# A change to a kernel

A Trainium2 kernel in Tile. Each change is traced through the code before it is run; then its result is given, and at the end why.

## The inputs

From the reference program:

~~~python
D_MODEL = 1024
BATCH = 1
SEQ = 2048
DEPTH = 1
LRU_WIDTH = D_MODEL
LRU_BLOCKS = 16
LRU_BLOCK_W = LRU_WIDTH // LRU_BLOCKS
LRU_C = 8.0
CONV_K = 4
SSD_HEAD_DIM = 64
SSD_INNER = D_MODEL
SSD_HEADS = SSD_INNER // SSD_HEAD_DIM
SSD_GROUPS = 2
SSD_HPG = SSD_HEADS // SSD_GROUPS
SSD_STATE = 128
SSD_CHUNK = 128
MIX_WIDTH = LRU_WIDTH + SSD_INNER
SPLITS = (LRU_WIDTH, LRU_WIDTH, SSD_INNER, SSD_INNER,
          SSD_GROUPS * SSD_STATE, SSD_GROUPS * SSD_STATE, SSD_HEADS)
IN_COLS = sum(SPLITS)
SSD_CONV_CH = SSD_INNER + 2 * SSD_GROUPS * SSD_STATE
D_FF = -(-8 * D_MODEL // (3 * 256)) * 256
EPS = 1e-6
kernel_name = "hymba_style_rglru_ssd_hybrid"
_drawn_inputs = setup_inputs
def setup_inputs(seed: int = 0) -> dict:
    key = jax.random.key(seed)
    ks = jax.random.split(key, 24)
    f32 = jnp.float32
    L = DEPTH
    def nrm(k, shape, scale):
        return jax.random.normal(k, shape, f32) * scale
    def gain(k, shape):
        return 1.0 + 0.05 * jax.random.normal(k, shape, f32)
    x = jax.random.normal(ks[0], (BATCH, SEQ, D_MODEL), f32)
    a_init = jax.random.uniform(ks[9], (L, LRU_WIDTH), f32, 0.9, 0.999)
    s = a_init ** (1.0 / LRU_C)
    lru_lambda = jnp.log(s) - jnp.log1p(-s)
    dt0 = jnp.exp(jax.random.uniform(ks[13], (L, SSD_HEADS), f32, math.log(1e-3), math.log(1e-1)))
    ssd_dt_bias = dt0 + jnp.log(-jnp.expm1(-dt0))
    ssd_a_log = jnp.log(jax.random.uniform(ks[14], (L, SSD_HEADS), f32, 1.0, 16.0))
    return {
        "x": x,
        "pre_mix_norm": gain(ks[1], (L, D_MODEL)),
        "w_in": nrm(ks[2], (L, D_MODEL, IN_COLS), D_MODEL ** -0.5),
        "lru_conv_w": nrm(ks[3], (L, CONV_K, LRU_WIDTH), CONV_K ** -0.5),
        "lru_conv_b": nrm(ks[4], (L, LRU_WIDTH), 0.01),
        "lru_wa": nrm(ks[5], (L, LRU_BLOCKS, LRU_BLOCK_W, LRU_BLOCK_W), LRU_BLOCK_W ** -0.5),
        "lru_ba": nrm(ks[6], (L, LRU_WIDTH), 0.01),
        "lru_wx": nrm(ks[7], (L, LRU_BLOCKS, LRU_BLOCK_W, LRU_BLOCK_W), LRU_BLOCK_W ** -0.5),
        "lru_bx": nrm(ks[8], (L, LRU_WIDTH), 0.01),
        "lru_lambda": lru_lambda,
        "lru_out_norm": gain(ks[10], (L, LRU_WIDTH)),
        "ssd_conv_w": nrm(ks[11], (L, CONV_K, SSD_CONV_CH), CONV_K ** -0.5),
        "ssd_conv_b": nrm(ks[12], (L, SSD_CONV_CH), 0.01),
        "ssd_dt_bias": ssd_dt_bias,
        "ssd_a_log": ssd_a_log,
        "ssd_d": gain(ks[15], (L, SSD_HEADS)),
        "ssd_out_norm": gain(ks[16], (L, SSD_INNER)),
        "w_out": nrm(ks[17], (L, MIX_WIDTH, D_MODEL), MIX_WIDTH ** -0.5),
        "post_mix_norm": gain(ks[18], (L, D_MODEL)),
        "pre_ffn_norm": gain(ks[19], (L, D_MODEL)),
        "w_gate": nrm(ks[20], (L, D_MODEL, D_FF), D_MODEL ** -0.5),
        "w_up": nrm(ks[21], (L, D_MODEL, D_FF), D_MODEL ** -0.5),
        "w_down": nrm(ks[22], (L, D_FF, D_MODEL), D_FF ** -0.5),
        "post_ffn_norm": gain(ks[23], (L, D_MODEL)),
    }
def setup_inputs(seed=0):
    import zlib
    import numpy as np
    out = dict(_drawn_inputs(seed))
    spreads = {}
    factors = {'lru_ba': 8.0, 'lru_bx': 8.0, 'ssd_conv_b': 6.925, 'ssd_d': 5.554}
    for name, (base, spread) in spreads.items():
        noise = np.random.default_rng([zlib.crc32(name.encode()), seed]).standard_normal(out[name].shape)
        drawn = base * np.exp(spread * noise) if base else spread * noise
        out[name] = __import__('jax').numpy.asarray(drawn.astype(out[name].dtype))
    for name, factor in factors.items():
        out[name] = (out[name] * factor).astype(out[name].dtype)
    return out
~~~

## The kernel

This version passes the check below. Parts that the changes do not touch are left out, as marked.

~~~python
from contextlib import ExitStack
import concourse.bass as bass
import concourse.tile as tile
from concourse import mybir
from concourse.masks import make_identity, make_upper_triangular
from concourse._compat import with_exitstack
F32 = mybir.dt.float32
F32R = mybir.dt.float32r
AF = mybir.ActivationFunctionType
ALU = mybir.AluOpType
PSUM = bass.MemoryType.PSUM
DRAM = bass.MemoryType.DRAM
P = 128
T = 2048
D = 1024
KD = D // P
TB = 1024
NB = T // TB
HB = 512
NC = TB // P
NH = 16
FF = 2816
NF = FF // P
EPS = 1e-6
NT4 = 9
HQ = 60
WARM = 24
WS = ((0, 2, 2, 0, 0, 0, 0, 0), (0, 2, 2, 1, 1, 1, 0, 0))
KF = NF // 2
SITES = (1, 1, 0, 1)
T_LX, T_LG, T_Z, T_X, T_B, T_C, T_DT = 0, 8, 16, 24, 32, 34, 36
PK = {}
_o = 0
for _n, _w in (("g_pre", 8), ("lcw", 32), ("lcb", 8), ("ba", 8), ("bx", 8), ("lam", 8), ("lon", 8),
               ("scw", 48), ("scb", 12), ("sd", 8), ("son", 8), ("g_ffn", 8)):
    PK[_n] = (_o, _w)
    _o += _w
NPK = _o
@with_exitstack
def hybrid_layer(ctx: ExitStack, tc: tile.TileContext, x, xT, w_in, w_dt, pack, heads, rows, wa, wx, w_out, w_gu, w_dn, out):
    nc = tc.nc
    v, a, te, g, sy = nc.vector, nc.scalar, nc.tensor, nc.gpsimd, nc.sync
    const = ctx.enter_context(tc.tile_pool(name="const", bufs=1))
    small = ctx.enter_context(tc.tile_pool(name="small", bufs=2))
    rawp = ctx.enter_context(tc.tile_pool(name="rawp", bufs=4))
    splp = ctx.enter_context(tc.tile_pool(name="splp", bufs=4))
    hxs = ctx.enter_context(ExitStack())
    hxp = hxs.enter_context(tc.tile_pool(name="hxp", bufs=32))
    dram = ctx.enter_context(tc.tile_pool(name="dram", bufs=1, space=DRAM))
    g_dr = dram.tile([NC * NB, P, 16, P], F32, name="g_dr")
    x1_dr = dram.tile([T, D], F32, name="x1_dr")
    acc_dr = dram.tile([P, TB], F32, name="acc_dr")
    cs_dr = dram.tile([NB, NH, TB], F32, name="cs_dr")
    h_dr = [[dram.tile([P, 4, HB], F32, name=f"h_dr{b}_{o}") for o in range(7)] for b in range(NB)]
    f_dr = [[dram.tile([P, KF, HB], F32, name=f"f_dr{b}_{o}") for o in range(7)] for b in range(NB)]
    t_dr = [dram.tile([P, KF, HB], F32, name=f"t_dr{o}") for o in range(4)]
    pk = const.tile([P, NPK], F32, name="pk")
    def par(n, i=0, w=None):
        o, full = PK[n]
        return pk[:, o + i:o + i + (w or 1)]
    hd = const.tile([P, 2 * NH], F32, name="hd")
    lam = const.tile([P, 8], F32, name="lam")
    a.dma_start(out=pk, in_=pack)
    ident = const.tile([P, P], F32, name="ident")
    make_identity(nc, ident)
    ones = const.tile([P, P], F32, name="ones")
    v.memset(ones, 1.0)
    warm = const.tile([P, 1], F32, name="warm")
    a.activation(out=warm, in_=ones[:, 0:1], func=AF.Sqrt)
    r12 = const.tile([P, 2, NC * NB], F32, name="r12")
    def rstd_of(ss, out, n, more=EPS):
        s = small.tile([P, 8], F32, name="rs_s")[:, :n]
        y = small.tile([P, 8], F32, name="rs_y")[:, :n]
        t = small.tile([P, 8], F32, name="rs_t")[:, :n]
        vv = small.tile([P, 8], F32, name="rs_v")[:, :n]
        v.tensor_scalar(out=vv, in0=ss, scalar1=1.0 / D, scalar2=more, op0=ALU.mult, op1=ALU.add)
        a.activation(out=s, in_=vv, func=AF.Sqrt)
        v.reciprocal(out=y, in_=s)
        v.tensor_mul(out=t, in0=y, in1=y)
        v.tensor_mul(out=t, in0=t, in1=vv)
        v.tensor_scalar(out=t, in0=t, scalar1=-0.5, scalar2=1.5, op0=ALU.mult, op1=ALU.add)
        v.tensor_mul(out=out, in0=y, in1=t)
    def softplus_small(pool, xin, out, shape):
        t = [pool.tile(shape, F32, name=f"sp{i}") for i in range(4)]
# ... lines 85 to 98 left out
    def rms_of(acc, r):
        ps = pq.tile([P, NC, P], F32, name="pq")
        for c in range(NC):
            te.matmul(ps[:, c, 0:1], lhsT=acc[:, c * P:(c + 1) * P], rhs=ones[:, 0:1], start=True, stop=True)
        st = small.tile([P, NC], F32, name="ss_t")
        v.tensor_copy(out=st, in_=ps[:, :, 0])
        rstd_of(st, r, NC)
    def sumsq(b, j, acc):
        rms_of(acc, r12[:, j, b * NC:(b + 1) * NC])
    def raw_tile():
        return rawp.tile([P, D], F32, name="raw")
    def split(raw, w=D):
        hi = splp.tile([P, D], F32R, name="s_hi")[:, :w]
        lo = splp.tile([P, D], F32R, name="s_lo")[:, :w]
        a.copy(out=hi, in_=raw)
        v.tensor_sub(out=lo, in0=raw, in1=hi.bitcast(F32))
        return hi, lo
    def mm3(o, wh, wl, hi, lo, start, stop):
        te.matmul(o, lhsT=wh, rhs=hi, start=start, stop=False)
        te.matmul(o, lhsT=wh, rhs=lo, start=False, stop=False)
        te.matmul(o, lhsT=wl, rhs=hi, start=False, stop=stop)
    def bc(ap, shape):
        return ap.broadcast_to(shape)
    mp = ctx.enter_context(ExitStack())
    pp = mp.enter_context(tc.tile_pool(name="pp", bufs=2, space=PSUM))
    pq = mp.enter_context(tc.tile_pool(name="pq", bufs=2, space=PSUM))
    def load_xT(tiles, b, hh, k2):
        t0 = b * TB + hh * HB
        sy.dma_start(out=tiles[k2], in_=xT[2 * k2:2 * k2 + 2, :, t0:t0 + HB].rearrange("k p t -> p k t"))
    def spread(r, lo, n, tmp):
        dg = tmp.rearrange("p (c t) -> p c t", t=P)[:, 0:n]
        v.tensor_tensor(out=dg, in0=bc(ident[:, None, :], [P, n, P]), in1=bc(r[:, lo:lo + n, None], [P, n, P]), op=ALU.mult)
        ps = pq.tile([P, TB], F32, name="pq")
        for h in range(n // 4):
            te.matmul(ps[:, h * HB:(h + 1) * HB], lhsT=ones, rhs=tmp[:, h * HB:(h + 1) * HB], start=True, stop=True)
        return ps
    def build_hT(hT, xt, hh, gain=False):
        for k in range(KD):
            z = xt[k // 2][:, k % 2]
            hi = hxp.tile([P, HB], F32R, name="hx")
            lo = hxp.tile([P, HB], F32R, name="hx")
            if gain:
                a.activation(out=hi, in_=z, func=AF.Copy, scale=par("g_pre", k))
                v.scalar_tensor_tensor(out=lo, in0=z, scalar=par("g_pre", k), in1=hi.bitcast(F32),
                                       op0=ALU.mult, op1=ALU.subtract)
            else:
                a.copy(out=hi, in_=z)
                v.tensor_sub(out=lo, in0=z, in1=hi.bitcast(F32))
            hT[k, hh] = (hi, lo)
    def half_product(ps, w, hT, hh, ks=range(KD)):
        wh, wl = w
        o = ps[:, hh * HB:(hh + 1) * HB]
        for k in ks:
            c = slice(k * P, (k + 1) * P)
            if wl is None:
                te.matmul(o, lhsT=wh[:, c], rhs=hT[k, hh][0], start=(k == 0), stop=False)
                te.matmul(o, lhsT=wh[:, c], rhs=hT[k, hh][1], start=False, stop=(k == KD - 1))
            else:
                mm3(o, wh[:, c], wl[:, c], *hT[k, hh], k == 0, k == KD - 1)
    def col_product(ps, w, hT, hook=None):
        for hh in range(2):
            if hh and hook:
                hook()
            half_product(ps, w, hT, hh)
    class Stream:
        def __init__(self, order, load, ahead):
            self.order, self.load, self.ahead = order, load, ahead
            self.ready, self.pos, self.used = {}, 0, 0
        def fill(self, n):
            while self.pos < min(self.used + n, len(self.order)):
                self.ready[self.pos] = self.load(self.order[self.pos])
                self.pos += 1
        def next(self, idx):
            assert self.order[self.used] == idx
            self.fill(1 + self.ahead)
            self.used += 1
            return self.ready.pop(self.used - 1)
    def load_in(idx):
        raw = raw_tile()
        if idx != T_DT:
            sy.dma_start(out=raw, in_=w_in[idx])
            return split(raw)
        sy.dma_start(out=raw[:, 0:2 * NH * KD].rearrange("p (k c) -> p k c", c=2 * NH), in_=w_dt)
        r3 = raw[:, 0:2 * NH * KD].rearrange("p (k c) -> p k c", c=2 * NH)
        hi = splp.tile([P, D], F32R, name="s_hi")
        h3 = hi.rearrange("p (k c) -> p k c", c=P)
        v.memset(h3[:, :, 2 * NH:P].bitcast(F32), 0.0)
        a.copy(out=h3[:, :, 0:2 * NH], in_=r3)
        v.tensor_sub(out=h3[:, :, NH:2 * NH], in0=r3[:, :, NH:2 * NH], in1=h3[:, :, 0:NH].bitcast(F32))
        return hi, None
    tiles = [b * NC + i + 4 * j for b in range(NB) for i in range(4) for j in range(2)]
    def load_g(t):
        res = []
        for j in range(2):
            gr = raw_tile()
            sy.dma_start(out=gr.rearrange("p (k t) -> p k t", t=P), in_=g_dr[t][:, 8 * j:8 * j + 8, :])
            res.append(split(gr))
        return res
    def load_wo(pool, k):
        raw = raw_tile()
        sy.dma_start(out=raw, in_=w_out[k])
        gain = par("lon", k) if k < 8 else par("son", k - 8)
        res = []
        for dd in range(2):
            ds_ = slice(dd * HB, (dd + 1) * HB)
            if k < 8:
                hi, lo = (hxp.tile([P, HB], F32R, name="hx") for _ in range(2))
            else:
                hi, lo = (pool.tile([P, HB], F32R, name="wob", bufs=24 if k < 14 else 8) for _ in range(2))
# ... lines 208 to 212 left out
    def half(gs, j, hook=None):
        ps = (pp, pq)[j].tile([P, D], F32, name=("pp", "pq")[j])
        gh, gl = gs[j]
        for k in range(8):
            c = slice(k * P, (k + 1) * P)
            for dd in range(2):
                mm3(ps[:, dd * HB:(dd + 1) * HB], gh[:, c], gl[:, c], *wo[8 * j + k][dd], k == 0, k == 7)
            if hook:
                hook(k)
        return ps
    wo, gq = [], []
    with ExitStack() as fr:
        fc = fr.enter_context(tc.tile_pool(name="fc", bufs=1, reuse_waits="tile"))
        tl = fr.enter_context(tc.tile_pool(name="tl", bufs=1, reuse_waits="tile"))
        tp = fr.enter_context(tc.tile_pool(name="tp", bufs=1, reuse_waits="tile"))
        tri = fc.tile([P, P], F32, name="tri")
        make_upper_triangular(nc, tri)
        order = [T_DT]
        for gi in range(2):
# ... lines 232 to 237 left out
        def t4(shape=(P, TB)):
            w = 1
            for n in shape[1:]:
                w *= n
            t = tl.tile([P, TB], F32, name="t4", bufs=NT4)[:, :w]
            if len(shape) == 3:
                t = t.rearrange("p (a b) -> p a b", b=shape[2])
            elif len(shape) == 4:
                t = t.rearrange("p (a b c) -> p a b c", b=shape[2], c=shape[3])
            return t
        def wide(name):
            return tp.tile([P, 2, NC, P], F32, name=name, bufs=2)
        def conv(ps, hidx, cw, cb, outname, bufs=2, scaled=False):
            xr = tp.tile([P, TB + 4], F32, name="xr", bufs=2)
            v.tensor_copy(out=xr[:, 0:3], in_=halo[:, hidx, :])
            y = tp.tile([P, TB], F32, name=outname, bufs=bufs)
# ... lines 254 to 263 left out
        def gate_of(ps, func, scaled):
            t = t4()
            if scaled:
                v.tensor_tensor(out=t, in0=ps, in1=rsb, op=ALU.mult)
                ps = t
            a.activation(out=t, in_=ps, func=func)
            return t
        def spill(gt, kt, b):
            a.dma_start(out=g_dr[b * NC:(b + 1) * NC, :, kt, :].rearrange("c p t -> p c t"),
                        in_=gt.rearrange("p (c t) -> p c t", t=P))
        def accum(gt, sq, acc, first):
            if first:
                a.activation(out=acc, in_=gt, func=AF.Square)
            else:
                a.activation(out=sq, in_=gt, func=AF.Square)
                v.tensor_add(out=acc, in0=acc, in1=sq)
        stages = []
        def site(n):
            if stages:
                for _ in range(SITES[n]):
                    if next(stages[0], 1):
                        stages.pop()
                        break
        def lru_proj(b, i, hT, hook=None):
            site(0)
            px = pp.tile([P, TB], F32, name="pp")
            wx = ws.next(T_LX + i)
            if hook:
                pg = pp.tile([P, TB], F32, name="pp")
# ... lines 293 to 304 left out
            else:
                pg = pp.tile([P, TB], F32, name="pp")
# ... lines 307 to 309 left out
        def gates(b, bd):
# ... lines 311 to 319 left out
            for q, z in enumerate(("Bt", "SM")):
                lo = tp.tile([P, 4, 2, P], F32R, name=z, bufs=1)
# ... lines 322 to 325 left out
        def lru_mix(b, i, lx, gl, acc, bdl):
            th = []
            lh, ll = (tl.tile([P, TB], F32R, name="t4", bufs=NT4) for _ in range(2))
# ... lines 329 to 331 left out
            for j in range(2):
                pr = pq.tile([P, TB], F32, name="pq")
# ... lines 334 to 353 left out
            spill(gl, i, b)
            accum(gl, th[0], acc, i == 0)
            if i == 7:
                if b + 1 < NB:
                    yield
                    sumsq(b, 0, acc)
                else:
                    a.dma_start(out=acc_dr, in_=acc)
        def ssd_dt(b, hT, pd=None):
            if pd is None:
                pd = pp.tile([P, TB], F32, name="pp")
                col_product(pd, ws.next(T_DT), hT)
            dr = tp.tile([P, NC, P], F32, name="Bt", bufs=1).rearrange("p c l -> p (c l)")
            a.copy(out=dr, in_=pd)
            return dr
        def ssd_dt2(b, dr):
            pt = pq.tile([P, NC, P], F32, name="pq")
            for c in range(NC):
                te.transpose(pt[:, c, :], dr[:, c * P:(c + 1) * P], ident)
            sh = [P, NC, NH]
            dtx = tp.tile(sh, F32, name="dtx")
            dt = tp.tile(sh, F32, name="dt")
            if b == 0:
                rb = bc(rtok[:, 0, :, None], sh)
                v.tensor_tensor(out=dtx, in0=pt[:, :, NH:2 * NH], in1=rb, op=ALU.mult)
                v.tensor_tensor(out=dt, in0=pt[:, :, 0:NH], in1=rb, op=ALU.mult)
                v.tensor_tensor(out=dtx, in0=dtx, in1=bc(hd[:, None, 0:NH], sh), op=ALU.add)
                v.tensor_tensor(out=dtx, in0=dt, in1=dtx, op=ALU.add)
            else:
                v.tensor_tensor(out=dtx, in0=pt[:, :, NH:2 * NH], in1=bc(hd[:, None, 0:NH], sh), op=ALU.add)
                v.tensor_tensor(out=dtx, in0=pt[:, :, 0:NH], in1=dtx, op=ALU.add)
            softplus_small(tp, dtx, dt, sh)
            v.tensor_tensor(out=dtx, in0=dt, in1=bc(amat[:, None, :], sh), op=ALU.mult)
            return dt, dtx
        def ssd_dt3(b, dt, dta):
            sh = [P, NC, NH]
            fl = "p c h -> p (c h)"
            pc = pq.tile([P, 2, 512], F32, name="pq")
            te.matmul(pc[:, 0, 0:P], lhsT=tri, rhs=dta.rearrange(fl), start=True, stop=True)
            te.matmul(pc[:, 1, 0:P], lhsT=ones, rhs=dta.rearrange(fl), start=True, stop=True)
            pr = pq.tile([P, TB], F32, name="pq")
            for c in range(NC):
                te.matmul(pr[0:NH, c * P:(c + 1) * P], lhsT=dta[:, c, :], rhs=tri, start=True, stop=True)
            cr = tp.tile([P, NC, P], F32, name="Bt", bufs=1).rearrange("p c l -> p (c l)")[0:NH, :]
            v.tensor_copy(out=cr, in_=pr[0:NH, :])
            sy.dma_start(out=cs_dr[b], in_=cr)
            cs = tp.tile(sh, F32, name="cs")
            a.copy(out=cs.rearrange(fl), in_=pc[:, 0, 0:P])
            ed = tp.tile(sh, F32, name="ed")
            v.tensor_tensor(out=ed.rearrange(fl), in0=pc[:, 1, 0:P], in1=cs.rearrange(fl), op=ALU.subtract)
            a.activation(out=ed, in_=ed, func=AF.Exp)
            aet = tp.tile([P, NH, NC], F32, name="aet")
            a.activation(out=aet, in_=pc[:, 1, 0:P].rearrange("p (c h) -> p h c", h=NH), func=AF.Exp)
            return dt, cs, ed, aet
        def ssd_group(b, gi, hT, between, done=None):
            site(0)
            if done:
                pb, pcx = done
            else:
                pb = pp.tile([P, TB], F32, name="pp")
                col_product(pb, ws.next(T_B + gi), hT)
            site(1)
            B = conv(pb, 8 + 8 + gi, lambda k: par("scw", 4 * (8 + gi) + k), par("scb", 8 + gi), "lx", scaled=b == 0)
            a.activation(out=B, in_=B, func=AF.Silu)
            between()
            if not done:
                pcx = pp.tile([P, TB], F32, name="pp")
                col_product(pcx, ws.next(T_C + gi), hT, lambda: site(2))
            site(3)
            C = conv(pcx, 8 + 10 + gi, lambda k: par("scw", 4 * (10 + gi) + k), par("scb", 10 + gi), "Cc", bufs=1, scaled=b == 0)
            a.activation(out=C, in_=C, func=AF.Silu)
            return B, C
        def ssd_group2(B, C):
            pt = pq.tile([P, NC, P], F32, name="pq")
            for c in range(NC):
                te.transpose(pt[:, c, :], B[:, c * P:(c + 1) * P], ident)
            Bt = tp.tile([P, NC, P], F32, name="Bt", bufs=1)
            a.copy(out=Bt, in_=pt)
            psc = pq.tile([P, NC, P], F32, name="pq")
            for c in range(NC):
                s = slice(c * P, (c + 1) * P)
                te.matmul(psc[:, c, :], lhsT=B[:, s], rhs=C[:, s], start=True, stop=True)
            SM = tp.tile([P, NC, P], F32, name="SM", bufs=1)
            v.tensor_tensor(out=SM, in0=psc, in1=bc(tri[:, None, :], [P, NC, P]), op=ALU.mult)
            return C, Bt, SM
        def ssd_proj(b, xi, hT):
            site(0)
            px = pp.tile([P, TB], F32, name="pp")
            col_product(px, ws.next(T_X + xi), hT)
            site(1)
            xc = conv(px, 8 + xi, lambda k: par("scw", 4 * xi + k), par("scb", xi), "lx", scaled=b == 0)
            a.activation(out=xc, in_=xc, func=AF.Silu)
            pz = pp.tile([P, TB], F32, name="pp")
            col_product(pz, ws.next(T_Z + xi), hT, lambda: site(2))
            site(3)
            return xc, gate_of(pz, AF.Silu, b == 0)
        def ssd_mix(b, xi, xc, sz, dts, grp, acc):
            dt, cs, ed, aet = dts
            C, Bt, SM = grp
            h0 = 2 * xi
            L = wide("L")
            for j in range(2):
                sy.dma_start(out=L[:, j].rearrange("p c l -> p (c l)"), in_=cs_dr[b, h0 + j].partition_broadcast(P))
            pt = pq.tile([P, NC, 2, 64], F32, name="pq")
            for c in range(NC):
                te.transpose(pt[:, c].rearrange("p j d -> p (j d)"), xc[:, c * P:(c + 1) * P], ident)
            xd = t4((P, NC, 2, 64))
            v.tensor_tensor(out=xd, in0=pt, in1=bc(dt[:, :, h0:h0 + 2, None], [P, NC, 2, 64]), op=ALU.mult)
            xe = t4((P, NC, 2, 64))
            v.tensor_tensor(out=xe, in0=xd, in1=bc(ed[:, :, h0:h0 + 2, None], [P, NC, 2, 64]), op=ALU.mult)
            er = t4()
            for j in range(2):
                sy.dma_start(out=er[64 * j:64 * j + 64, :], in_=cs_dr[b, h0 + j].partition_broadcast(64))
            a.activation(out=er, in_=er, func=AF.Exp)
            csb = bc(cs.rearrange("p c h -> p h c")[:, h0:h0 + 2, :, None], [P, 2, NC, P])
            v.tensor_tensor(out=L, in0=L, in1=csb, op=ALU.subtract)
            v.tensor_scalar(out=L, in0=L, scalar1=0.0, scalar2=None, op0=ALU.min)
            a.activation(out=L, in_=L, func=AF.Exp)
            yield
            pst = pq.tile([P, NC, P], F32, name="pq")
            for c in range(NC):
                te.matmul(pst[:, c, :], lhsT=Bt[:, c, :], rhs=xe[:, c].rearrange("p j d -> p (j d)"), start=True, stop=True)
            U = t4((P, NC, P))
            for c in range(NC):
                for j in range(2):
                    q = slice(64 * j, 64 * j + 64)
                    v.scalar_tensor_tensor(out=U[:, c, q], in0=(sc[:, xi, q] if c == 0 else U[:, c - 1, q]),
                                           scalar=aet[:, h0 + j, c:c + 1], in1=pst[:, c, q],
                                           op0=ALU.mult, op1=ALU.add)
            v.tensor_tensor(out=L, in0=L, in1=bc(SM[:, None, :, :], [P, 2, NC, P]), op=ALU.mult)
            yield
            po = pq.tile([P, NC, P], F32, name="pq")
            for c in range(NC):
                te.matmul(po[:, c, :], lhsT=(sc[:, xi, :] if c == 0 else U[:, c - 1, :]),
                          rhs=C[:, c * P:(c + 1) * P], start=True, stop=True)
            if b + 1 < NB:
                a.copy(out=sc[:, xi, :], in_=U[:, NC - 1, :])
            v.tensor_tensor(out=er, in0=po.rearrange("p c l -> p (c l)"), in1=er, op=ALU.mult)
            v.scalar_tensor_tensor(out=xc, in0=xc, scalar=par("sd", xi), in1=er, op0=ALU.mult, op1=ALU.add)
            py = pq.tile([P, NC, P], F32, name="pq")
            for c in range(NC):
                for j in range(2):
                    te.matmul(py[64 * j:64 * j + 64, c, :], lhsT=xd[:, c, j, :], rhs=L[:, j, c, :], start=True, stop=True)
            v.tensor_tensor(out=xc, in0=py.rearrange("p c l -> p (c l)"), in1=xc, op=ALU.add)
            v.tensor_mul(out=sz, in0=xc, in1=sz)
            spill(sz, 8 + xi, b)
            accum(sz, xe.rearrange("p c j d -> p (c j d)"), acc, xi == 0)
        def rows_wide():
            return [w.rearrange("p j c l -> p j (c l)")[:, j] for w in (wide("L"), wide("L")) for j in range(2)]
        def wdn_sums(k):
            qs, tt = wide("L").rearrange("p j c l -> p (j c l)"), wide("L").rearrange("p j c l -> p (j c l)")
            for q in range(4):
                sy.dma_start(out=qs[:, q * HB:(q + 1) * HB], in_=w_dn[q, :, k, :])
            b11, b12, b21, b22 = (qs[:, q * HB:(q + 1) * HB] for q in range(4))
            t1, t2, t3, t4_ = (tt[:, q * HB:(q + 1) * HB] for q in range(4))
            v.tensor_sub(out=t1, in0=b12, in1=b11)
            v.tensor_sub(out=t2, in0=b22, in1=t1)
            v.tensor_sub(out=t3, in0=b22, in1=b12)
            v.tensor_sub(out=t4_, in0=b21, in1=t2)
            for o, z in enumerate((t1, t2, t3, t4_)):
                a.dma_start(out=t_dr[o][:, k, :], in_=z)
        def normed(ts, b, hh):
            xt = pairs(ts)
            for k2 in range(4):
                load_xT(xt, b, hh, k2)
            ps = spread(rtok[:, b], 4 * hh, 4, t4())
            for k in range(KD):
                z = xt[k // 2][:, k % 2]
                v.scalar_tensor_tensor(out=z, in0=z, scalar=par("g_pre", k), in1=ps[:, 0:HB], op0=ALU.mult, op1=ALU.mult)
            return xt
        def pairs(ts):
            return [t.rearrange("p (k t) -> p k t", t=HB) for t in ts]
        hT = {}
        rsb = fc.tile([P, TB], F32, name="rsb")
        rtok = fc.tile([P, NB, NC], F32, name="rtok")
        halo = fc.tile([P, 20, 3], F32, name="halo")
        v.memset(halo, 0.0)
        hc = fc.tile([P, 8], F32, name="hc")
        v.memset(hc, 0.0)
        sc = fc.tile([P, 8, P], F32, name="sc")
        v.memset(sc, 0.0)
        warmup = pq.tile([P, TB], F32, name="pq")
        with tc.high_priority(offset=HQ):
            for n in range(WARM):
                te.matmul(warmup[:, n % 8 * P:(n % 8 + 1) * P], lhsT=ones, rhs=ones, start=True, stop=True)
        xa, xb = pairs([t4() for _ in range(4)]), pairs(rows_wide())
        for k2 in range(4):
            load_xT(xa, 0, 0, k2)
            if k2 < 3:
                ws.fill(k2 + 1)
        for k2 in range(4):
            load_xT(xb, 0, 1, k2)
        sy.dma_start(out=hd, in_=heads.partition_broadcast(P))
        sy.dma_start(out=lam, in_=pack[:, PK["lam"][0]:PK["lam"][0] + 8])
        acc = tl.tile([P, TB], F32, name="acc", bufs=1)
        firsts = [pp.tile([P, TB], F32, name="pp"), pp.tile([P, TB], F32, name="pp"), pq.tile([P, TB], F32, name="pq")]
        w3 = [ws.ready.pop(n) for n in range(3)]
        ws.used = 3
        for hh, xt in enumerate((xa, xb)):
            build_hT(hT, xt, hh, True)
            for k in range(KD):
                for ps, w in zip(firsts, w3):
                    half_product(ps, w, hT, hh, [k])
            ah = acc[:, hh * HB:(hh + 1) * HB]
            for k2 in range(4):
                sq = tp.tile([P, TB], F32, name="lx", bufs=2)
                a.activation(out=sq, in_=xt[k2].rearrange("p k t -> p (k t)"), func=AF.Square)
                if k2 == 0:
                    v.tensor_add(out=ah, in0=sq[:, 0:HB], in1=sq[:, HB:])
                else:
                    v.tensor_add(out=ah, in0=ah, in1=sq[:, 0:HB])
                    v.tensor_add(out=ah, in0=ah, in1=sq[:, HB:])
        rms_of(acc, rtok[:, 0])
        a.copy(out=rsb, in_=spread(rtok[:, 0], 0, NC, t4()))
        ss = small.tile([P, 8], F32, name="h_ss")
        for hh in range(2):
            for i, xr in enumerate([t4() for _ in range(4)]):
                r0 = TB + hh * HB + i * P
                sy.dma_start(out=xr, in_=x[r0:r0 + P, :])
                a.activation(out=xr, in_=xr, func=AF.Square, accum_out=ss[:, 4 * hh + i:4 * hh + i + 1])
        rstd_of(ss, rtok[:, 1], NC)
        amat = fc.tile([P, NH], F32, name="amat")
        a.activation(out=amat, in_=hd[:, NH:2 * NH], func=AF.Exp)
        v.tensor_scalar(out=amat, in0=amat, scalar1=-1.0, scalar2=None, op0=ALU.mult)
        wk = 0
        for b in range(NB):
            dr = ssd_dt(b, hT, None if b else firsts[0])
            acc = None
            for gi in range(2):
                dtq = []
                def between():
                    if gi == 0:
                        dtq.extend(ssd_dt2(b, dr))
                BC = ssd_group(b, gi, hT, between, None if b or gi else firsts[1:])
                if gi == 0:
                    dts = ssd_dt3(b, *dtq)
                    acc = tl.tile([P, TB], F32, name="acc", bufs=1)
                grp = ssd_group2(*BC)
                for i in range(4):
                    xs = ssd_proj(b, 4 * gi + i, hT)
                    stages.append(ssd_mix(b, 4 * gi + i, *xs, dts, grp, acc))
            if b == 0:
                bd = fc.tile([P, 8, 2, P], F32R, name="bd")
                hb = fc.tile([P, 16], F32, name="hb")
                v.tensor_scalar(out=hb, in0=par("ba", 0, 16), scalar1=0.5, scalar2=None, op0=ALU.mult)
                c2 = fc.tile([P, 8], F32, name="c2")
                nl = fc.tile([P, 8], F32, name="nl")
# ... lines 601 to 604 left out
            for i in range(8):
                hook = None
                if i == 7:
                    if b + 1 < NB:
                        def hook():
                            with tc.high_priority(offset=HQ):
                                build_hT(nhT, xa, 0)
                    else:
                        def hook():
                            wo.extend(load_wo(None, k) for k in range(4))
                if b + 1 < NB and i == 4:
                    xa = normed(rows_wide(), b + 1, 0)
                if b + 1 < NB and i == 6:
                    xb = [tp.tile([P, TB], F32, name="Cc", bufs=1), t4(), raw_tile()]
                    xb.append(tp.tile([P, NC, P], F32, name="Bt", bufs=1).rearrange("p c l -> p (c l)"))
                    xb = normed(xb, b + 1, 1)
                if b + 1 == NB and i == 7:
                    gq.append(load_g(tiles[0]))
                if b + 1 < NB and i == 7:
                    ws.fill(4)
                xs = lru_proj(b, i, hT, hook)
                if i == 7:
                    if b + 1 < NB:
                        with tc.high_priority(offset=HQ):
                            build_hT(nhT, xb, 1)
# ... lines 630 to 632 left out
                if i == 0:
                    bdl = gates(b, bd)
                    sumsq(b, 1, acc)
                    acc = tl.tile([P, TB], F32, name="acc", bufs=1)
                for _ in range(WS[b][i]):
                    wdn_sums(wk)
                    wk += 1
                stages.append(lru_mix(b, i, *xs, acc, bdl))
            hT = nhT
            if b + 1 == NB:
                firsts = {n: half(gq[n], 0) for n in range(2)}
                while stages:
                    site(3)
    def build_op(b, o, halloc, ralloc=raw_tile):
        res = []
        for j in range(2):
            r = ralloc().rearrange("p (k c) -> p k c", c=HB)
            sy.dma_start(out=r, in_=h_dr[b][o][:, 2 * j:2 * j + 2, :])
            for k in range(2):
                hi, lo = halloc(), halloc()
                a.copy(out=hi, in_=r[:, k])
                v.tensor_sub(out=lo, in0=r[:, k], in1=hi.bitcast(F32))
                res.append((hi, lo))
        return res
    def load_gu(f, salloc, halloc, lalloc):
        rg, ru = raw_tile(), raw_tile()
        sy.dma_start(out=rg, in_=w_gu[f])
        sy.dma_start(out=ru, in_=w_gu[NF + f])
        A1 = split(rg)
        S = salloc()
# ... lines 663 to 669 left out
        a.copy(out=h22, in_=ru[:, HB:])
# ... lines 671 to 676 left out
    def hx_tile():
        return hxp.tile([P, HB], F32R, name="hx")
    with ExitStack() as orr:
        oc = orr.enter_context(tc.tile_pool(name="oc", bufs=1, reuse_waits="tile"))
        ow1 = orr.enter_context(tc.tile_pool(name="ow1", bufs=1, reuse_waits="tile"))
        ow2 = orr.enter_context(tc.tile_pool(name="ow2", bufs=1, reuse_waits="tile"))
        pmw = oc.tile([P, D], F32, name="pmw")
        sy.dma_start(out=pmw, in_=rows[0].partition_broadcast(P))
        gpf = oc.tile([P, D], F32, name="gpf")
        sy.dma_start(out=gpf, in_=rows[2].partition_broadcast(P))
        wo += [load_wo(ow2 if k < 14 else ow1, k) for k in range(8, 16)]
        xn, turn = {}, []
        def turned(b, i, j, xnt):
            ps = pq.tile([P, KD, P], F32, name="pq")
            for k in range(KD):
                te.transpose(ps[:, k, :], xnt[:, k * P:(k + 1) * P], ident)
            xT = oc.tile([P, KD, P], F32, name="xT", bufs=2)
# ... lines 694 to 697 left out
            else:
                x0, x1 = xn.pop(i), xT
                tt = oc.tile([P, 4, 4, P], F32, name="S")
# ... lines 701 to 708 left out
        def staged():
            stage[0] += 1
            return raw_tile() if stage[0] % 3 else oc.tile([P, D], F32, name="ob")
        for n, t in enumerate(tiles):
            gs = gq.pop(0)
            if n == len(tiles) - 2:
                def hook(k):
                    if k % 2 == 0:
                        ops0[k // 2] = build_op(0, k // 2, hx_tile, staged)
                firsts[n] = half(gs, 0)
                firsts[n + 1] = half(gq[0], 0, hook)
                pre = load_gu(forder[0], lambda: oc.tile([P, 4, HB], F32, name="S"),
                              lambda: splp.tile([P, D], F32R, name="s_hi"), lambda: splp.tile([P, D], F32R, name="s_lo"))
# ... lines 722 to 724 left out
            if n == 4:
                acc = raw_tile()
                sy.dma_start(out=acc, in_=acc_dr)
                sumsq(NB - 1, 0, acc)
            if n + 2 < len(tiles):
                gq.append(load_g(tiles[n + 2]))
            xnt = oc.tile([P, D], F32, name="xn", bufs=2)
            sy.dma_start(out=xnt, in_=x[t * P:(t + 1) * P, :])
            mx = oc.tile([P, D], F32, name="mx", bufs=2)
            a.activation(out=mx, in_=pss[0], func=AF.Copy, scale=r12[:, 0, t:t + 1])
            v.scalar_tensor_tensor(out=mx, in0=pss[1], scalar=r12[:, 1, t:t + 1], in1=mx, op0=ALU.mult, op1=ALU.add)
            junk = oc.tile([P, D], F32, name="ob")
            ss = small.tile([P, 2], F32, name="o_ss")
            rs = small.tile([P, 2], F32, name="o_rs")
            a.activation(out=junk, in_=mx, func=AF.Square, accum_out=ss[:, 0:1])
            rstd_of(ss[:, 0:1], rs[:, 0:1], 1)
            v.scalar_tensor_tensor(out=mx, in0=mx, scalar=rs[:, 0:1], in1=pmw, op0=ALU.mult, op1=ALU.mult)
            v.tensor_add(out=mx, in0=mx, in1=xnt)
            a.dma_start(out=x1_dr[t * P:(t + 1) * P, :], in_=mx)
            b, i, j = t // NC, t % 4, (t % NC) // 4
            if b + 1 < NB or i < 3:
                a.activation(out=junk, in_=mx, func=AF.Square, accum_out=ss[:, 1:2])
                rstd_of(ss[:, 1:2], rs[:, 1:2], 1)
                v.scalar_tensor_tensor(out=xnt, in0=mx, scalar=rs[:, 1:2], in1=gpf, op0=ALU.mult, op1=ALU.mult)
                turn.append(lambda b=b, i=i, j=j, xnt=xnt: turned(b, i, j, xnt))
    mp.close()
    pf = ctx.enter_context(tc.tile_pool(name="pf", bufs=8, space=PSUM, reuse_waits="tile"))
    def bank():
        return pf.tile([P, HB], F32, name="pf")
    with ExitStack() as fa:
        fo = fa.enter_context(tc.tile_pool(name="fo", bufs=1, reuse_waits="tile"))
        fs = fa.enter_context(tc.tile_pool(name="fs", bufs=1, reuse_waits="tile"))
        fx = fa.enter_context(tc.tile_pool(name="fx", bufs=1, reuse_waits="tile"))
        fh = fa.enter_context(tc.tile_pool(name="fh", bufs=1, reuse_waits="tile"))
        def load_next(f):
            return load_gu(f, lambda: fs.tile([P, 4, HB], F32, name="S"),
                           lambda: fo.tile([P, HB], F32R, name="a22h", bufs=2),
                           lambda: fo.tile([P, HB], F32R, name="a22l", bufs=2))
        forders = [forder, forder[::-1]]
        ws = Stream(forder + forder[::-1][1:], load_next, 0)
        ws.ready[0], ws.pos = pre, 1
        def hy_tile():
            return fh.tile([P, HB], F32R, name="hy", bufs=24)
        def op_tile(m):
            return hx_tile if m < 4 else hy_tile
        half0 = []
        def late_rows(j, res):
            r = raw_tile()
            t0 = (NB - 1) * TB + j * HB + 3 * P
            sy.dma_start(out=r, in_=x1_dr[t0:t0 + P, :])
            ss = small.tile([P, 2], F32, name="o_ss")
            rs = small.tile([P, 2], F32, name="o_rs")
            for q in range(2):
                a.activation(out=res(), in_=r[:, q * HB:(q + 1) * HB], func=AF.Square, accum_out=ss[:, q:q + 1])
            v.tensor_add(out=ss[:, 0:1], in0=ss[:, 0:1], in1=ss[:, 1:2])
            rstd_of(ss[:, 0:1], rs[:, 0:1], 1)
            v.tensor_scalar(out=r, in0=r, scalar1=rs[:, 0:1], scalar2=None, op0=ALU.mult)
            xs = []
            for q in range(2):
                ps = bank()
                for k in range(4):
                    te.transpose(ps[:, k * P:(k + 1) * P], r[:, q * HB + k * P:q * HB + (k + 1) * P], ident)
                xs.append(res())
                for k in range(4):
                    c = slice(k * P, (k + 1) * P)
                    a.activation(out=xs[-1][:, c], in_=ps[:, c], func=AF.Copy, scale=par("g_ffn", 4 * q + k))
            put = [(B11, xs[0]), (B21, xs[1])] if j == 0 else [(B22, xs[1])]
            if j == 0:
                half0.extend(xs)
            else:
                (x0, x2), (x1, x3) = half0, xs
                t1, t2, t3, t4_ = (res() for _ in range(4))
                v.tensor_sub(out=t1, in0=x1, in1=x0)
                v.tensor_sub(out=t2, in0=x3, in1=t1)
                v.tensor_sub(out=t3, in0=x3, in1=x1)
                v.tensor_sub(out=t4_, in0=x2, in1=t2)
                put += [(T1, t1), (T2, t2), (T3, t3), (T4, t4_)]
            for o, z in put:
                a.dma_start(out=h_dr[NB - 1][o][:, :, 3 * P:], in_=z.rearrange("p (k c) -> p k c", c=P))
        for b in range(NB):
            if b == 0:
# ... lines 806 to 810 left out
            for fi, f in enumerate(forders[b]):
                if b == 0 or fi:
                    wq = ws.next(f)
                nxt = b + 1 < NB and fi == NF - 1
                def build_next(m):
                    if b == 0 and fi == 0 and B21 <= m <= T3:
                        ops[m + 3] = build_op(0, m + 3, op_tile(m + 3))
                    if nxt:
                        nops[m] = build_op(b + 1, m, op_tile(m))
                def prod(m):
                    ps = bank()
                    (wh, wl), j = wq[m]
                    for k in range(4):
                        c = slice(j * HB + k * P, j * HB + (k + 1) * P)
                        mm3(ps, wh[:, c], wl[:, c], *ops[m][k], k == 0, k == 3)
                    return ps
                def tmp():
                    pool, name = ((fx, "ft"), (fo, "fu"))[fi % 2]
                    return pool.tile([P, HB], F32, name=name, bufs=5)
                def res():
                    return fo.tile([P, HB], F32, name="fo", bufs=12)
                if b + 1 < NB and 3 <= fi < 5:
                    late_rows(fi - 3, res)
                p1 = prod(B11)
                m1, c11, u2, u3, c22 = (tmp() for _ in range(5))
                f0, f1 = res(), res()
                a.copy(out=m1, in_=p1)
                p2 = prod(B21)
                build_next(B11)
# ... lines 840 to 868 left out
                else:
                    (a11, a21), (a12, a22) = (held.pop(k), (f0, f1))[::1 if f >= KF else -1]
                    s1, s2, s3, s4 = (res() for _ in range(4))
                    v.tensor_add(out=s1, in0=a21, in1=a22)
                    v.tensor_sub(out=s2, in0=s1, in1=a11)
# ... lines 874 to 878 left out
    with ExitStack() as fb:
        fd = fb.enter_context(tc.tile_pool(name="fd", bufs=1, reuse_waits="tile"))
        fy = fb.enter_context(tc.tile_pool(name="fy", bufs=1, reuse_waits="tile"))
        pfw = fy.tile([P, D], F32, name="pfw")
        a.dma_start(out=pfw, in_=rows[1].partition_broadcast(P))
        bsrc = [w_dn[0], w_dn[2], t_dr[1], t_dr[2], t_dr[0], t_dr[3], w_dn[3]]
        def ssplit(src, k, n, shared=False):
            if shared:
                r = raw_tile()[:, :n * HB]
                sy.dma_start(out=r.rearrange("p (k c) -> p k c", c=HB), in_=src[:, k:k + n, :])
                return split(r, n * HB)
            r = fd.tile([P, D], F32, name="draw", bufs=5)[:, :n * HB]
            sy.dma_start(out=r.rearrange("p (k c) -> p k c", c=HB), in_=src[:, k:k + n, :])
            hi = fd.tile([P, D], F32R, name="d_hi", bufs=8)[:, :n * HB]
            lo = fd.tile([P, D], F32R, name="d_lo", bufs=8)[:, :n * HB]
            a.copy(out=hi, in_=r)
            v.tensor_sub(out=lo, in0=r, in1=hi.bitcast(F32))
            return hi, lo
        NT = 4 * NB
        def prod(o, ks=range(0, KF, 2), shared=()):
            ps = [bank() for _ in range(NT)]
            for k0 in ks:
                n = min(2, KF - k0)
                ab = [ssplit(f_dr[b][o], k0, n, (k0, b) in shared) for b in range(NB)]
                bh, bl = ssplit(bsrc[o], k0, n, (k0, NB) in shared)
                for k in range(n):
                    c = slice(k * HB, (k + 1) * HB)
                    for t in range(NT):
                        ah, al = ab[t // 4]
                        q = slice(k * HB + t % 4 * P, k * HB + (t % 4 + 1) * P)
                        mm3(ps[t], ah[:, q], al[:, q], bh[:, c], bl[:, c],
                            k0 == ks[0] and k == 0, k0 == ks[-1] and k == n - 1)
            return ps
        def prod_tiles(o):
            bs = [ssplit(bsrc[o], k0, min(2, KF - k0)) for k0 in range(0, KF, 2)]
            def load_a(t):
                res = []
                for k0, n in ((0, 8), (8, KF - 8)):
                    r = raw_tile()[:, :n * P]
                    sy.dma_start(out=r.rearrange("p (k c) -> p k c", c=P),
                                 in_=f_dr[t // 4][o][:, k0:k0 + n, t % 4 * P:(t % 4 + 1) * P])
                    hi, lo = split(r, n * P)
                    res += [(hi[:, i * P:(i + 1) * P], lo[:, i * P:(i + 1) * P]) for i in range(n)]
                return res
# ... lines 923 to 932 left out
        def square_mul(y, t, e, room=None):
            junk = fy.tile([P, HB], F32, name="fjunk", bufs=1)
            ss = fy.tile([P, 1], F32, name="f_ss", bufs=4)
            a.activation(out=junk, in_=y[:, t], func=AF.Square, accum_out=ss)
            v.tensor_mul(out=y[:, t] if room is None else room, in0=y[:, t], in1=pfw[:, e * HB:(e + 1) * HB])
            return ss
        def first_half(y, t, e):
            m = fy.tile([P, 1], F32, name="f_ms", bufs=NT)
            v.tensor_scalar(out=m, in0=square_mul(y, t, e), scalar1=1.0 / D, scalar2=EPS, op0=ALU.mult, op1=ALU.add)
            return m
        def rows_of(j, t):
            r0 = t // 4 * TB + j * HB + t % 4 * P
            return slice(r0, r0 + P)
        def load_x1(j, t):
            xt = fy.tile([P, D], F32, name="fx1", bufs=4)
            sy.dma_start(out=xt, in_=x1_dr[rows_of(j, t), :])
            return xt
        def second_half(ys, t, j, e, m, xt, room=None):
            rs = fy.tile([P, 1], F32, name="f_rs", bufs=2)
            rstd_of(square_mul(ys[e], t, e, room), rs, 1, m)
            for z, q in ((0, a), (1, sy)):
                h = slice(z * HB, (z + 1) * HB)
                y = room if z == e and room is not None else ys[z][:, t]
                v.scalar_tensor_tensor(out=xt[:, h], in0=y, scalar=rs, in1=xt[:, h],
                                       op0=ALU.mult, op1=ALU.add)
                q.dma_start(out=out[rows_of(j, t), h], in_=xt[:, h])
        m1, u2, u3, c22 = (fy.tile([P, NT, HB], F32, name=z) for z in ("m1", "u2", "u3", "c22"))
# ... lines 960 to 970 left out
        for t in range(NT):
            p4 = fy.tile([P, D], F32, name="fx1", bufs=4)[:, :HB]
# ... lines 973 to 997 left out
def _cols(w, n):
    import numpy as np
    return np.ascontiguousarray(w.reshape(KD, P, n, P).transpose(2, 1, 0, 3))
def kernel(**inputs):
# ... lines 1002 to 1005 left out
    def chan(z):
        z = z.reshape(-1, z.shape[-1])
        return z.reshape(z.shape[0], -1, P).transpose(2, 1, 0).reshape(P, -1)
# ... lines 1009 to 1030 left out
    args = [nc.dram_tensor(k, z.shape, mybir.dt.from_np(z.dtype), kind="ExternalInput").ap() for k, z in arrays.items()]
    args.append(nc.dram_tensor("out_dram", (T, D), F32, kind="ExternalOutput").ap())
# ... lines 1033 to 1037 left out
~~~

## The check

Each version is built for the chip and then run in the instruction-level simulator with its race detector on. The run must end, and the outputs must be finite and agree with the reference within bounds. A version can fail by a data race, a semaphore race, a deadlock, NaN or inf, wrong values, a read of memory that it has not written, or a refusal by the build. The simulator fills memory that was never written with NaN and refuses most reads of bytes that still belong to an earlier tile. Tile gives a tile its slot at its first write; tiles of one tag take their slots in the order in which the code first writes them, while other ready work may be reordered; a deadlock over slots is found when the kernel is built. The race detector takes semaphore waits and drains, with what follows from them, as order. Queue order serves between TensorE's matmuls and transposes, except in the row-tile case below; on another engine it does not order a compute instruction's write after an earlier compute instruction's read, whatever the distance. It also counts as data races, when nothing orders them, two engines on one PSUM bank and 32-partition quadrant, reads included; two matmuls from different row tiles of one tiling mode into one bank and quadrant; and two Pool instructions in which different Q7 cores both read or both write the same 16 partitions, the cores being counted from each operand's start partition. A wait on an engine's compute instruction covers its earlier compute instructions. Most reads of SBUF or PSUM bytes last written under another tensor's name are refused, padding included.

## Change 1, to the kernel above

~~~diff
--- before.py
+++ after.py
@@ -52,6 +52,7 @@
     acc_dr = dram.tile([P, TB], F32, name="acc_dr")
     cs_dr = dram.tile([NB, NH, TB], F32, name="cs_dr")
     h_dr = [[dram.tile([P, 4, HB], F32, name=f"h_dr{b}_{o}") for o in range(7)] for b in range(NB)]
+    r_dr = dram.tile([NB, NC, P], F32, name="r_dr")
     f_dr = [[dram.tile([P, KF, HB], F32, name=f"f_dr{b}_{o}") for o in range(7)] for b in range(NB)]
     t_dr = [dram.tile([P, KF, HB], F32, name=f"t_dr{o}") for o in range(4)]
     pk = const.tile([P, NPK], F32, name="pk")
@@ -125,13 +126,14 @@
     def load_xT(tiles, b, hh, k2):
         t0 = b * TB + hh * HB
         sy.dma_start(out=tiles[k2], in_=xT[2 * k2:2 * k2 + 2, :, t0:t0 + HB].rearrange("k p t -> p k t"))
-    def spread(r, lo, n, tmp):
-        dg = tmp.rearrange("p (c t) -> p c t", t=P)[:, 0:n]
-        v.tensor_tensor(out=dg, in0=bc(ident[:, None, :], [P, n, P]), in1=bc(r[:, lo:lo + n, None], [P, n, P]), op=ALU.mult)
-        ps = pq.tile([P, TB], F32, name="pq")
-        for h in range(n // 4):
-            te.matmul(ps[:, h * HB:(h + 1) * HB], lhsT=ones, rhs=tmp[:, h * HB:(h + 1) * HB], start=True, stop=True)
-        return ps
+    def put_norm(b, row_tile):
+        ps = pq.tile([P, NC, P], F32, name="pq")
+        te.transpose(ps[0:NC, 0, :], rtok[:, b, :], ident)
+        row = row_tile()[0:NC, :]
+        v.tensor_copy(out=row, in_=ps[0:NC, 0, :])
+        sy.dma_start(out=r_dr[b], in_=row)
+    def get_norm(out, b, lo, n):
+        sy.dma_start(out=out, in_=r_dr[b, lo:lo + n].rearrange("c t -> (c t)").partition_broadcast(P))
     def build_hT(hT, xt, hh, gain=False):
         for k in range(KD):
             z = xt[k // 2][:, k % 2]
@@ -516,10 +518,11 @@
             xt = pairs(ts)
             for k2 in range(4):
                 load_xT(xt, b, hh, k2)
-            ps = spread(rtok[:, b], 4 * hh, 4, t4())
+            rw = t4()[:, 0:HB]
+            get_norm(rw, b, 4 * hh, 4)
             for k in range(KD):
                 z = xt[k // 2][:, k % 2]
-                v.scalar_tensor_tensor(out=z, in0=z, scalar=par("g_pre", k), in1=ps[:, 0:HB], op0=ALU.mult, op1=ALU.mult)
+                v.scalar_tensor_tensor(out=z, in0=z, scalar=par("g_pre", k), in1=rw, op0=ALU.mult, op1=ALU.mult)
             return xt
         def pairs(ts):
             return [t.rearrange("p (k t) -> p k t", t=HB) for t in ts]
@@ -564,7 +567,8 @@
                     v.tensor_add(out=ah, in0=ah, in1=sq[:, 0:HB])
                     v.tensor_add(out=ah, in0=ah, in1=sq[:, HB:])
         rms_of(acc, rtok[:, 0])
-        a.copy(out=rsb, in_=spread(rtok[:, 0], 0, NC, t4()))
+        put_norm(0, lambda: tp.tile([P, P], F32, name="r_row", bufs=1))
+        get_norm(rsb, 0, 0, NC)
         ss = small.tile([P, 8], F32, name="h_ss")
         for hh in range(2):
             for i, xr in enumerate([t4() for _ in range(4)]):
@@ -572,6 +576,7 @@
                 sy.dma_start(out=xr, in_=x[r0:r0 + P, :])
                 a.activation(out=xr, in_=xr, func=AF.Square, accum_out=ss[:, 4 * hh + i:4 * hh + i + 1])
         rstd_of(ss, rtok[:, 1], NC)
+        put_norm(1, lambda: tp.tile([P, P], F32, name="r_row", bufs=1))
         amat = fc.tile([P, NH], F32, name="amat")
         a.activation(out=amat, in_=hd[:, NH:2 * NH], func=AF.Exp)
         v.tensor_scalar(out=amat, in0=amat, scalar1=-1.0, scalar2=None, op0=ALU.mult)
@@ -585,12 +590,12 @@
                     if gi == 0:
                         dtq.extend(ssd_dt2(b, dr))
                 BC = ssd_group(b, gi, hT, between, None if b or gi else firsts[1:])
-                if gi == 0:
-                    dts = ssd_dt3(b, *dtq)
-                    acc = tl.tile([P, TB], F32, name="acc", bufs=1)
                 grp = ssd_group2(*BC)
                 for i in range(4):
                     xs = ssd_proj(b, 4 * gi + i, hT)
+                    if gi + i == 0:
+                        dts = ssd_dt3(b, *dtq)
+                        acc = tl.tile([P, TB], F32, name="acc", bufs=1)
                     stages.append(ssd_mix(b, 4 * gi + i, *xs, dts, grp, acc))
             if b == 0:
                 bd = fc.tile([P, 8, 2, P], F32R, name="bd")
@@ -768,22 +773,25 @@
         def op_tile(m):
             return hx_tile if m < 4 else hy_tile
         half0 = []
-        def late_rows(j, res):
-            r = raw_tile()
+        def late_norm(j, res):
+            r = [res() for _ in range(2)]
             t0 = (NB - 1) * TB + j * HB + 3 * P
-            sy.dma_start(out=r, in_=x1_dr[t0:t0 + P, :])
             ss = small.tile([P, 2], F32, name="o_ss")
             rs = small.tile([P, 2], F32, name="o_rs")
             for q in range(2):
-                a.activation(out=res(), in_=r[:, q * HB:(q + 1) * HB], func=AF.Square, accum_out=ss[:, q:q + 1])
+                sy.dma_start(out=r[q], in_=x1_dr[t0:t0 + P, q * HB:(q + 1) * HB])
+                a.activation(out=res(), in_=r[q], func=AF.Square, accum_out=ss[:, q:q + 1])
             v.tensor_add(out=ss[:, 0:1], in0=ss[:, 0:1], in1=ss[:, 1:2])
             rstd_of(ss[:, 0:1], rs[:, 0:1], 1)
-            v.tensor_scalar(out=r, in0=r, scalar1=rs[:, 0:1], scalar2=None, op0=ALU.mult)
+            for q in range(2):
+                v.tensor_scalar(out=r[q], in0=r[q], scalar1=rs[:, 0:1], scalar2=None, op0=ALU.mult)
+            return r
+        def late_rows(j, r, res):
             xs = []
             for q in range(2):
                 ps = bank()
                 for k in range(4):
-                    te.transpose(ps[:, k * P:(k + 1) * P], r[:, q * HB + k * P:q * HB + (k + 1) * P], ident)
+                    te.transpose(ps[:, k * P:(k + 1) * P], r[q][:, k * P:(k + 1) * P], ident)
                 xs.append(res())
                 for k in range(4):
                     c = slice(k * P, (k + 1) * P)
@@ -829,8 +837,10 @@
                     return pool.tile([P, HB], F32, name=name, bufs=5)
                 def res():
                     return fo.tile([P, HB], F32, name="fo", bufs=12)
-                if b + 1 < NB and 3 <= fi < 5:
-                    late_rows(fi - 3, res)
+                if b + 1 < NB and fi in (3, 5):
+                    late = late_norm((fi - 3) // 2, res)
+                if b + 1 < NB and fi in (4, 6):
+                    late_rows((fi - 4) // 2, late, res)
                 p1 = prod(B11)
                 m1, c11, u2, u3, c22 = (tmp() for _ in range(5))
                 f0, f1 = res(), res()
~~~

### Trace

1. The diff, hunk by hunk.
 - `r_dr`, DRAM [2, 8, 128] fp32.
 - `spread` is removed (one pq tile, `ones` matmuls). `put_norm` is added (pq transpose, copy, DMA to `r_dr`), with `get_norm` (broadcast DMA).
 - `normed`: `rw`, a t4 tile of 512 columns, replaces the PSUM operand.
 - Startup: `rsb` is filled by DMA, with new tag `r_row` (tp, bufs=1, 512 bytes).
 - `put_norm(1, ...)` after `rstd_of(ss, rtok[:, 1], NC)`.
 - Block loop: `ssd_dt3` and `acc` move from before `ssd_group2` to after the first `ssd_proj`.
 - `late_rows` splits into `late_norm` (tag `fo`) and `late_rows`.
 - Calls at fi 3/5 and 4/6.

2. `put_norm` operands. `te.transpose(ps[0:NC, 0, :], rtok[:, b, :], ident)` has data [128, 8] and identity [128, 128], so the output is [8, 128]: 512 bytes in one bank, partitions 0-7. VectorE reads exactly partitions 0-7 into `row`, a [8, 128] slice. The DMA writes [8, 128] into `r_dr[b]`. Element (c, p) is `rtok[p, b, c]`, the rstd of token c*128+p. No unwritten row of `r_row` is read.

3. `get_norm` shapes. `r_dr[0, 0:8]` flattens to 1024 and is broadcast to `rsb` [128, 1024]. For `normed`, `lo=4*hh, n=4` gives 512 against `rw` [128, 512]. These are the values `spread` produced. Who writes them first? Row 0 is written by `put_norm(0)` just before its read, and row 1 by `put_norm(1)` before the b loop, well ahead of `normed(..., b + 1, ...)`. The Trainium skill's DMA page says that a DMA reading what another wrote needs the completion semaphore. Both go through the tile `r_dr`, so the dependency is tracked and a wait is placed.

4. PSUM slots at startup. pq has bufs=2. `warmup` is done after its matmuls, and `firsts[2]` holds one slot until the C conv of b=0. `rms_of`, `put_norm(0)` and `put_norm(1)` take the other in turn, each released by a VectorE copy. `r_row` bufs=1: the second copy waits for the first DMA, which depends on nothing later. This closes.

5. `normed` slots. The old call also took one `t4()` after the pair tiles. `rw`'s last reader is the k=7 `scalar_tensor_tensor`, before any later t4 allocation in the code. The live count in code order is unchanged. VectorE now takes both tensors from SBUF, both starting at partition 0, so quadrants agree.

6. Space. Growth is 512 bytes in tp. Visible tags in this phase: const and small about 2.6 KB, rawp 16384, splp 32768, hxp 65536, tl 40960, tp about 49.7 KB, fc about 17.4 KB, near 225.4 KB in bytes/1000. That is above 208 KiB (212992) and below 224 KiB (229376). Since the version before passes, the applied limit must be at least its total, and 512 bytes more likely fit. Left-out lines may hold further tags, so the total is not exact.

7. The moved `ssd_dt3`. Names first: `dts` and `acc` are assigned at `gi + i == 0`, before `stages.append(ssd_mix(...))`. `dtq` is re-created per gi, but only gi=0 uses it, and it was filled in `between`. `acc` is None until then, and no pending stage captures that None. For b=1, a pending `lru_mix` of b=0 holds its own `acc` object. Names close.

8. Tags used by the moved block: is any of them live across the new position? In `ssd_dt3`:
 `cr = tp.tile([P, NC, P], F32, name="Bt", bufs=1)...`
 In `ssd_group2`:
 `Bt = tp.tile([P, NC, P], F32, name="Bt", bufs=1)`
 They share pool and tag and have one slot.
 Old order for gi=0: `dr` written and read by the `ssd_dt2` transposes; `cr` written and stored to `cs_dr`; then the matrix `Bt` written. Each predecessor's last reader came before the next first write.
 New order for b=0, gi=0: `dr` (finished in `between`), matrix `Bt` written by `a.copy(out=Bt, in_=pt)`, then `ssd_proj` i=0, then `v.tensor_copy(out=cr, ...)`.

9. When is matrix `Bt` released? Its readers are the `pst` matmuls of `ssd_mix`, `lhsT=Bt[:, c, :]`, for i=0,1,2,3. At b=0, i=0 the list `stages` is empty, so `site` in `ssd_proj` advances nothing, and all four mixes come after `cr` in the code. So `cr`'s first write waits for all four `pst` groups.

10. Could all four `pst` groups run without `cr`? For i=0, `pst` needs `Bt` and `xe`; `xe` needs `ed` from `pc`, independent of `cr`. So i=0's `pst` alone may be free. Next, `L` and `er` of i=0 are loaded from `cs_dr[b, h0 + j]`, written only by `sy.dma_start(out=cs_dr[b], in_=cr)`. PSUM follows: pq has 2 slots in code order. In i=0, `po` is read by the multiply with `er`, and `py` uses `rhs=L[:, j, c, :]`. Both wait for `cs_dr`.

11. The cycle. `pst` of later i needs a pq slot behind `po` and `py` of i=0. Those release only after `er` and `L` are loaded; that needs `cs_dr`, which needs `cr`, which needs the `Bt` slot, which needs the later `pst` groups. Could reordering escape? First writes within tag pq keep code order, and i=3's `pst` lies behind i=0's `po` and `py` in it. The two slots are both held by then. No schedule escapes it, and no hunk alters `cr`'s tag or bufs.

12. Remaining place, `fo` with bufs=12. Worst point is fi=5: `half0` 2, held 2, `r` 2, `f0,f1` 2, `s1..s4` 4, which is 12, the junk tiles being free once written. It just fits if slots come from a free pool. The old sequence (`xs0` to `t1` twelve tiles later, `t1` reading `xs0`) would already have locked under strict rotation, so a free pool it is. Lines 840-868 are left out and may use `res`. Slices `r[q][:, k*P:(k+1)*P]` stay within 512 columns.

13. Weighing. The norm round trip through DRAM is sound, and the late-rows split fits its slots as far as printed. The `Bt` slot cycle is certain on every schedule and lies in the first block. The forecast is a deadlock over slots, found when the kernel is built.

Verdict before the run: it deadlocks (chance of passing: 3 in 100).

### Result

The version deadlocked.

~~~text
DeadlockException: Deadlock detected!
Tile Bt_742 (needed by I-743, InstTensorCopy from kernel.py::400) is waiting for a slot of tag 'Bt' (without tag= or offset=, a tile's tag is its name) of pool 'tp' (bufs=1); all of that tag's slots are held by Bt_582.
Tile xr_1478 (needed by I-1479, InstTensorCopy from kernel.py::254) is waiting for a slot of tag 'xr' (without tag= or offset=, a tile's tag is its name) of pool 'tp' (bufs=2); all of that tag's slots are held by xr_1064, xr_1271.
Tile pq_923 (needed by I-924, InstMatmult from kernel.py::489) is waiting for a slot of tag 'pq' (without tag= or offset=, a tile's tag is its name) of pool 'pq' (bufs=2); all of that tag's slots are held by pq_733, pq_831.
Tile lx_1066 (needed by I-1068, InstActivation from kernel.py::261) is waiting for a slot of tag 'lx' (without tag= or offset=, a tile's tag is its name) of pool 'tp' (bufs=2); all of that tag's slots are held by lx_664, lx_860.
Tile pp_1189 (needed by I-1196, InstMatmult from kernel.py::118) is waiting for a slot of tag 'pp' (without tag= or offset=, a tile's tag is its name) of pool 'pp' (bufs=2); all of that tag's slots are held by pp_1074, pp_868.
Tile s_hi_1399 (needed by I-1401, InstTensorCopy from kernel.py::114) is waiting for a slot of tag 's_hi' (without tag= or offset=, a tile's tag is its name) of pool 'splp' (bufs=4); all of that tag's slots are held by s_hi_1077, s_hi_1192, s_hi_1284, s_hi_985.
Tile raw_1756 (needed by I-1757, InstDMACopy from kernel.py::181) is waiting for a slot of tag 'raw' (without tag= or offset=, a tile's tag is its name) of pool 'rawp' (bufs=4); all of that tag's slots are held by raw_1397, raw_1489, raw_1610, raw_1675.
If the tiles on a line above must be live at the same time, raise bufs= for their tag or give some of them another tag.
  line 1043, in kernel: with tile.TileContext(nc) as tc:
~~~

## Trying a fix

Steps 8 to 11 found this fault. Bt_742 is `cr`, first written by the copy at line 400; Bt_582 is the matrix `Bt`. The copy also keeps its source, pq_733, so pq_923, `po` at line 489, waits. `cr` needs a slot outside tag `Bt`; `t4()` adds no bytes.

~~~diff
--- before.py
+++ after.py
@@ -397,5 +397,5 @@
             for c in range(NC):
                 te.matmul(pr[0:NH, c * P:(c + 1) * P], lhsT=dta[:, c, :], rhs=tri, start=True, stop=True)
-            cr = tp.tile([P, NC, P], F32, name="Bt", bufs=1).rearrange("p c l -> p (c l)")[0:NH, :]
+            cr = t4()[0:NH, :]
             v.tensor_copy(out=cr, in_=pr[0:NH, :])
             sy.dma_start(out=cs_dr[b], in_=cr)
~~~

At the moved call the first projection's gate tile is the printed `t4` user and the earlier mix has likely drained, so `cr` fits within nine slots. Its store to `cs_dr` releases it without needing any mix. The later tight place is tag `fo` at fi=5: twelve tiles for twelve slots by the printed count, with lines left out. Space does not grow. A pass is likely, with `fo` the main doubt. Chance of passing: 82 in 100.

The patched version passed the check.

The patched version passed, so the `Bt` slot cycle is gone and no second fault shows; it was not run on a chip. The patch cures the fault and keeps the moved call. It gives up one of the nine `t4` slots until the store to `cs_dr` ends. The forecast's "likely drained" rests on left-out lines of `lru_mix`. The run tests the hunks together, so none is proven alone.

## Why change 1 failed

The rule that decides the case is that a tile's first write needs a free slot of its tag, and tiles of one tag are first written in code order. It comes from the stated check and from the code's `bufs=1`. Before the change, `ssd_dt3` ran before `ssd_group2`, so `cr` was stored before the matrix was first written.

On a chip. The build stops while the instructions are being ordered, so no program exists and nothing reaches a chip.

The trace in hindsight. The forecast was right. Steps 8 to 10 decided it.

Step 11 errs in a detail. Of `po` and `py` it says "The two slots are both held by then". The message has `po` itself waiting, with pq_733 and pq_831 as holders. The trace overlooked `pr`, which stays held until `cr` is copied from it. Why pq_831, likely the `pst` of mix 0, is unreleased the message does not say.

Step 12 rested on left-out lines for the `fo` count, and step 6 on an incomplete space total. The patched version keeps the norm round trip, `r_row` and the split late rows and passes, so it settles those doubts.

To carry over. When a call is moved past another, list the tags of which both write tiles. Where the tiles now written first can fill all slots of such a tag, check whether their release depends on the tile now written second, directly or through other tiles or held slots, such as the DRAM tile and the PSUM slots here.
